# A change to a kernel

A Trainium2 kernel in raw Bass. Each change is traced through the code before it is run; then its result is given, and at the end why.

## The inputs

From the reference program:

~~~python
D_MODEL = 2048
BATCH = 1
SEQ = 256
DEPTH = 1
GRID_W = 64
CTX_LEN = 256
MIX_W = D_MODEL
GDN_W = MIX_W // 2
HYENA_W = MIX_W - GDN_W
GDN_HEADS = 8
GDN_HEAD_DIM = GDN_W // GDN_HEADS
GDN_CONV = 5
GDN_CHUNK = 64
HYENA_CONV = 3
HYENA_EMB = 33
HYENA_FILTER_W = 64
HYENA_DECAY_TARGET = 1e-2
HYENA_FAST_PCT = 0.3
HYENA_SLOW_PCT = 1.5
D_FF = ((8 * D_MODEL // 3 + 255) // 256) * 256
EPS = 1e-6
COL_K = 0
COL_V = COL_K + GDN_W
COL_Q = COL_V + GDN_W
COL_BETA = COL_Q + GDN_W
COL_Z = COL_BETA + 4 * GDN_HEADS
COL_HY = COL_Z + GDN_W
IN_COLS = COL_HY + 3 * HYENA_W
kernel_name = "hybrid_gdn_hyena_prefix_dit_block"
~~~

The reference program's inputs, by name, type and shape:

~~~text
x: float32 [1, 256, 2048]
c: float32 [1, 2048]
ctx: float32 [1, 256, 2048]
c_ctx: float32 [2048]
w_mod: float32 [1, 2048, 12288]
b_mod: float32 [1, 12288]
norm_pre_mix: float32 [1, 2048]
norm_post_mix: float32 [1, 2048]
norm_pre_ffn: float32 [1, 2048]
norm_post_ffn: float32 [1, 2048]
w_in: float32 [1, 2048, 7200]
conv_qkv: float32 [1, 5, 3072]
a_log: float32 [1, 2, 8]
dt_bias: float32 [1, 2, 8]
gdn_norm: float32 [1, 128]
conv_hy: float32 [1, 3, 3072]
conv_hy_b: float32 [1, 3072]
filt_w1: float32 [1, 33, 64]
filt_b1: float32 [1, 64]
filt_freq1: float32 [1, 64]
filt_w2: float32 [1, 64, 64]
filt_b2: float32 [1, 64]
filt_freq2: float32 [1, 64]
filt_w3: float32 [1, 64, 64]
filt_b3: float32 [1, 64]
filt_freq3: float32 [1, 64]
filt_w4: float32 [1, 64, 2048]
hyena_bias: float32 [1, 1024]
w_out: float32 [1, 2048, 2048]
w_gate: float32 [1, 2048, 5632]
w_up: float32 [1, 2048, 5632]
w_down: float32 [1, 5632, 2048]
~~~

## The kernel

This version passes the check below. Parts that the changes do not touch are left out, as marked.

~~~python
from contextlib import ExitStack
import numpy as np
import concourse.bass as bass
from concourse import mybir
F32 = mybir.dt.float32
F32R = mybir.dt.float32r
BF16 = mybir.dt.bfloat16
I32 = mybir.dt.int32
ALU = mybir.AluOpType
ACT = mybir.ActivationFunctionType
P = 128
D = 2048
KT_N = D // P
SEQ = 256
TOK = 512
# ... lines 16 to 29 left out
TILE = 2048
ORDER = ((2, 3, 0, 1), (3, 2, 1, 0))
# ... lines 32 to 34 left out
class Phase:
    def __init__(self, name, n, iters, raw=None, split=None, joined=False, loads=None):
        self.name, self.n, self.iters, self.joined = name, n, iters, joined
        self.loads = loads or [1] * n
        self.raw = raw or [j % RAW_SLOTS for j in range(n)]
        self.split = split or [j % SPLIT_SLOTS for j in range(n)]
class Stream:
    def __init__(self, phases):
        self.phases, base = {p.name: p for p in phases}, 0
        raw, split = [], []
# ... lines 45 to 51 left out
    def tile(self, p, i, j):
        return p.base + p.n * i + j
# ... lines 54 to 66 left out
    def at(self, t):
        p = next(p for p in reversed(list(self.phases.values())) if t >= p.base)
        return p, (t - p.base) // p.n, (t - p.base) % p.n
    def refill(self, p, i, j):
        if isinstance(i, int):
            t = self.tile(p, i, j)
            return [self.at(u) for u in range(t + 1, min(t + 4, self.total)) if self.release[u] == t]
        found = None
        for n in range(p.iters if p.joined else p.iters - 1):
            t = self.tile(p, n, j)
            ahead = [u - t for u in range(t + 1, min(t + 4, self.total)) if self.release[u] == t]
            if found is None:
                found = ahead
            if found != ahead:
                raise ValueError(f"{p.name}: tile {j} is followed by {found} and {ahead}")
        return [(p, i + (j + a) // p.n, (j + a) % p.n) for a in found]
    def landed(self, p, i, j):
        s = p.raw[j]
        before = sum(1 for t in range(p.base) if self.raw[t] == s)
        loads = [n if r == s else 0 for n, r in zip(p.loads, p.raw)]
        return 16 * (before + sum(loads) * i + sum(loads[:j + 1]))
def levels_mask():
    i, j = np.arange(CH)[:, None], np.arange(CH)[None, :]
    return np.stack([((i // (2 * s)) == (j // (2 * s))) & ((i // s) % 2 == 1) & ((j // s) % 2 == 0) for s in LEVELS])
def host_constants():
    f = np.float32
    i, j = np.arange(P)[:, None], np.arange(P)[None, :]
    c = {}
    m = levels_mask()
    pairs = m | m.transpose(0, 2, 1)
    blocks = np.stack([np.where((i // s) % 2 == 0, i >= j, i <= j) for s in LEVELS[1:]])
# ... lines 98 to 104 stand in the diff
    tile = lambda a: a.astype(f).reshape(2, P, SEQ).transpose(1, 0, 2)
    c["c_dft"] = np.stack([tile(C), tile(S), tile(C.T / SEQ), tile(-S.T / SEQ)], axis=1).copy()
    t32 = np.arange(SEQ, dtype=f)
    t01 = (t32 / f(SEQ - 1)).astype(f)
    bands = (EMB - 1) // 2
    freqs = np.linspace(1e-4, bands - 1, bands, dtype=f)
    ang = (f(2.0 * np.pi / SEQ) * t32[:, None] * freqs[None, :]).astype(f)
    z = np.concatenate([t01[:, None], np.cos(ang), -np.sin(ang)], axis=-1).astype(f)
# ... lines 113 to 119 stand in the diff
    ctx = ExitStack()
    with ctx:
        base0 = (nc.sbuf_base + 63) // 64 * 64
        KB = 1024
        def at(name, kb, shape, dt=F32):
            return nc.alloc_sbuf_tensor_at(name, shape, dt, offset=base0 + int(kb * KB))
        def sem(name):
            return ctx.enter_context(nc.semaphore(name))
        hh = at("h_hi", 0, [P, KT_N, TOK], F32R)
        hl = at("h_lo", 32, [P, KT_N, TOK], F32R)
# ... lines 130 to 139 stand in the diff
        modc = at("mod", 128, [P, 2, 96])
        bmod = at("bmod", 128.75, [P, 96])
        taps = at("taps", 129.125, [P, HEADS, 15])
# ... lines 143 to 146 left out
        hv = [at(f"head_vectors{u}", kb, [P, 7 * NCHUNK * 2]) for u, kb in enumerate((131, 205.0625))]
# ... lines 148 to 173 left out
        att, bS, vt = ([at(f"{n}{d}", G0_ + 34 + 2 * q + d, [P, 2, P]) for d in range(2)] for q, n in enumerate(("attn", "S", "v_new")))
# ... lines 175 to 177 left out
        trir = at("triangles", 205.75, [P, 2, P], F32R)
        bMr, bYr, bDTr, bDr = (at(n, G0_ + 1 + 2 * q, [P, NCHUNK, P], F32R)
                               for q, n in ((1, "g_f_hi"), (2, "g_b_lo"), (3, "g_f_lo"), (4, "g_b_hi")))
# ... lines 181 to 201 stand in the diff
        hb0 = at("hy_bias", 36, [1, HY_CH])
        fw = at("filter_w", 40, [P, 3 * FW + 2 * HY_CH])
        ab = at("taps_sum_diff", 48, [P, 2, 2, HY_CH])
# ... lines 205 to 211 stand in the diff
        pp = [[at(f"prod{part}{f}", kb, [P, HY_CH]) for f, kb in enumerate(kbs)]
              for part, kbs in enumerate(((162.0625, 166.0625), (170.0625, 179.0625)))]
        hyt = at("hy_products", 175.0625, [P, 2, 2, SEQ])
# ... lines 215 to 234 left out
        dss = at("down_sumsq", 21.0625, [P, 4, 2])
        rdiag = at("rms_diagonal", 20, [P, 2, P])
        res = at("result", 48, [P, KT_N, SEQ])
# ... lines 238 to 244 stand in the diff
        Fa0 = Phase("ffa0", 4, 1, [2, 0, 1, 2], [0, 2, 1, 0])
        Fa, Fb = Phase("ffa", 4, 5, RAW_OF_4, [1, 0] * 2), Phase("ffb", 4, 16, RAW_OF_4, [1, 0] * 2)
        DN_TILES = FF_T // 4
        DN = Phase("down", 44, 1, split=[1, 0] * 22, loads=[2 if q in (2, 5, 8) else 1 for q in range(DN_TILES)] * 4)
        st = Stream([GA, H0, Hf, H, HT, W0, W, Fa0, Fa, Fb, DN])
        st.plan()
        N_CONST, N_HEAD_CONST = 2, 6
        in_order = lambda a, p, first: (A[a], [first + j for j in range(p.n)], p.n)
# ... lines 253 to 259 left out
        DNK = 11
        kri_d = nc.dram_tensor("k_re_im_spilled", (P, KT_N, SEQ), F32, kind="Internal").ap()
        landed = [sem(f"raw_landed{s}") for s in range(RAW_SLOTS)]
        hi_ready, lo_ready, w_used = sem("w_hi_ready"), sem("w_lo_ready"), sem("w_tile_used")
        head_consts_in = sem("head_consts_in")
        c_in, consts_in, res_in, stored = sem("c_in"), sem("consts_in"), sem("res_in"), sem("stored")
        x_in = [sem(f"x_in{j}") for j in range(4)]
        cs_ready, cs_act, xsq_done, xsum_done, xn_done = sem("c_ready"), sem("c_act"), sem("x_squared"), sem("x_summed"), sem("x_normed")
        xsq_used, xsum_rows = sem("x_sq_used"), sem("x_sum_rows")
        mod_landed = [sem(f"mod_landed{s}") for s in range(len(mraw))]
        lev_in, rates_in, rates_pe, win_ready = sem("lev_in"), sem("window_rates_in"), sem("window_rates_spread"), sem("window_ready")
        mod_used, rows_out, rows_t, mod_cols = sem("mod_tile_used"), sem("mod_rows_out"), sem("mod_rows_t"), sem("mod_cols")
        mpiece_landed, mtile_landed, dpiece_landed = ([sem(f"mod_{n}_landed{s}") for s in range(c)]
                                                      for n, c in (("head", 3), ("out", 2), ("down", 4)))
        first_landed, first_used = [sem(f"mod_first_landed{j}") for j in range(4)], sem("mod_first_used")
        mtile_done, macc_used = sem("mod_late_piece_done"), sem("mod_sum_used")
        scal_ready, hx_ready, h_hi, h_lo = sem("scales_ready"), sem("h_ctx_scaled"), sem("h_hi_ready"), sem("h_lo_ready")
# ... lines 277 to 283 left out
        filt_in, filt_in2, fl_pe, fl_act, fl_dve = (sem("filter_mlp_in"), sem("filter_in"), sem("filter_pe"), sem("filter_act"),
                                                    sem("filter_dve"))
        filt_pad, filt_in_w = sem("filter_rows_padded"), sem("filter_inner_weights_in")
        kri_out, kri_in, dft_in = sem("k_re_im_stored"), sem("k_re_im_back"), sem("dft_back")
# ... lines 288 to 304 left out
        def wait_step(e, s, kind, h, name):
# ... lines 306 to 317 left out
        def w_sp(e, d, h, name):
            wait_step(e, scan_pe[d], "sp", h, name)
# ... lines 320 to 329 left out
        def tile_number(p, i, j):
            return st.tile(p, i, j) - 1
# ... lines 332 to 348 left out
        IDN, TRI, ONES = sq[:, 0], (sq[:, 1], sq[:, 2]), sq[:, 3]
        hvv = [t[:].rearrange("p (t c d) -> p t c d", t=7, c=NCHUNK) for t in hv]
        BETA, HALF_BETA, EG, NEG_BETA_EG, E_REM, E_LAST, BETA_GAP = range(7)
# ... lines 352 to 373 left out
        def split_hi(e, p, i, j):
            e.wait_ge(landed[p.raw[j]], st.landed(p, i, j))
            e.copy(whi[p.split[j]][:], raw[p.raw[j]][:]).then_inc(hi_ready, 1)
        def split_lo(e, p, i, j):
            e.wait_ge(hi_ready, st.tile(p, i, j) + 1)
            e.tensor_tensor(wlo[p.split[j]][:], raw[p.raw[j]][:], whi[p.split[j]][:].bitcast(F32),
                            ALU.subtract).then_inc(lo_ready, 1)
        def refill(e, split, p, i, j):
            e.wait_ge(w_used, st.tile(p, i, j) + 1)
            for u in st.refill(p, i, j):
                split(e, *u)
        def tile_done(e, p, i, j):
            e.wait_ge(w_used, st.tile(p, i, j) + 1)
        def tile_ready(e, p, i, j):
            e.wait_ge(hi_ready, st.tile(p, i, j) + 1)
            e.wait_ge(lo_ready, st.tile(p, i, j) + 1)
# ... lines 390 to 510 left out
        def uh_pe(pe, h, taps):
            pe.wait_ge(taps_done, taps)
            for t in range(2):
# ... lines 514 to 522 stand in the diff
            for k in range(k0, k1):
                last = mm3(pe, b[:, :n], p.split[j], k, hh[:, k, :n], hl[:, k, :n], k == 0, k == KT_N - 1)
            if k1 == KT_N:
                last.then_inc(w_used, 1)
        def filter_mlp_pe(pe, l):
            if l:
                pe.wait_ge(fl_act, l)
                pe.wait_ge(filt_in_w, 16 * 2)
            else:
                pe.wait_ge(filt_in, 16 * 3)
            w, x = (fw[0:FW, l * FW:(l + 1) * FW], fm[0:FW, 0]) if l else (fw[0:EMB, 0:FW], fm[0:EMB, 3])
            pe.matmul(G[3][0:FW, 0:SEQ], w, x, start=True, stop=True).then_inc(fl_pe, 1)
        def filter_taps_pe(pe, s):
            t, n = s // 4, s % 4
            if s == 0:
                pe.wait_ge(fl_act, 3)
# ... lines 539 to 544 left out
        def filter_dft_pe(pe, q, t):
            part, f, n = q // 4, (q // 2) % 2, q % 2
            if t == 0:
                if q == 0:
                    pe.wait_ge(fl_dve, 12)
                if q >= 3:
                    pe.wait_ge(fl_act, q + 1)
# ... lines 552 to 579 left out
        def first_out_piece(pe, j, q):
# ... lines 581 to 591 left out
            if q == 3:
                last.then_inc(w_used, 1)
        def gates_pe(pe, slot):
# ... lines 595 to 599 left out
            elif slot == 3:
# ... lines 601 to 603 left out
                pe.matmul(G[2][:, 0:64], ONES, gt[:, :, :], start=True, stop=True).then_inc(gates_t, 1)
# ... lines 605 to 658 left out
        def _(pe):
            def chunk(m, *between):
                for j in range(4):
                    t = 4 * m + j
                    s = MOD_SLOT[t]
# ... lines 664 to 674 stand in the diff
            def rows_to_columns(m):
                pe.wait_ge(rows_out, m + 1)
                if m:
                    pe.wait_ge(mod_cols, m)
                for b in range(4):
                    last = pe.matmul(G[1][:, b * 2:(b + 1) * 2], rows[:, b * P:(b + 1) * P], sel[:], start=True, stop=True)
                last.then_inc(rows_t, 1)
            def gates_part(k0, k1):
                if k0 == 0:
                    tile_ready(pe, GA, 0, 0)
                for k in range(k0, k1):
                    pe.wait_ge(h_lo, k + 1)
                    last = mm3(pe, G[2][:, :TOK], GA.split[0], k, hh[:, k, :], hl[:, k, :], k == 0, k == KT_N - 1)
                return last
# ... lines 689 to 695 stand in the diff
                pe.matmul(G[2][:, :], ONES, rr[:, 2], start=True, stop=True).then_inc(xsum_done, 1)
            def mlp(l):
                filter_mlp_pe(pe, l)
            def taps_(s0, s1):
                for s in range(s0, s1):
                    filter_taps_pe(pe, s)
            def spectrum(n):
                filter_dft_pe(pe, n // 2, n % 2)
            def first_chunk(j):
                pe.wait_ge(first_landed[j], 16)
                for kk in range(4):
# ... lines 707 to 746 stand in the diff
            last.then_inc(rows_t, 1)
            head_pe(pe, Hf, 0, 0, 0, 0)
            for i in range(H.iters):
# ... lines 750 to 752 left out
            def out_tile(j):
# ... lines 754 to 757 left out
                last.then_inc(w_used, 1)
                sum_squares(j + 1, (j + 1) % 2, False)
            def sum_squares(m, u, first, last=False):
                pe.wait_ge(wo_sq, m + 1)
                pe.matmul(G[0][:, :SEQ], ONES, osq[:, u], start=first, stop=last).then_inc(wo_sum, 1)
# ... lines 763 to 777 left out
            for k in range(KT_N):
                pe.wait_ge(s2_sq, k // 4 + 1 if k < 12 else k - 8)
                pe.matmul(G[3][:, :SEQ], ONES, xsq2[:, k % 8], start=(k == 0), stop=(k == KT_N - 1)).then_inc(s2_sum, 1)
# ... lines 781 to 785 left out
            def ff_tiles(p, i, m0, j0=0):
                for j in range(j0, 4):
# ... lines 788 to 792 left out
                    last.then_inc(w_used, 1)
            tile_ready(pe, Fa0, 0, 1)
            pe.wait_ge(ff_act, 1)
            for k in range(KT_N):
                pe.wait_ge(h2_lo, k + 1)
                for j in range(2):
                    last = mm_pair(pe, O[j], Fa0.split[j], k, h2[:, k], h2h[:, k], k == 0, k == KT_N - 1)
                    if k == KT_N - 1:
                        last.then_inc(w_used, 1)
# ... lines 802 to 806 left out
            for i in range(DN.iters):
                for j in range(DN.n):
# ... lines 809 to 823 left out
                    last.then_inc(w_used, 1)
# ... lines 825 to 885 left out
        def scan_act_(act, h, u, step):
# ... lines 887 to 893 left out
            for d in BOTH:
                w_sp(act, d, h, f"z{n}")
                if n < 3:
                    act.activation(vs[d][:], F[d][:, at_chunk(0)], ACT.Copy,
                                   scale=hvv[u][:, E_REM, ORDER[d][n], d:d + 1]).then_inc(scan_act[d], 1)
                if n >= 2:
                    act.copy(vt[d][:, 1], F[d][:, at_chunk(0)]).then_inc(scan_act[d], 1)
        def uh_act(act, h):
            act.wait_ge(uh_t, h + 1)
            act.copy(utok[:, :, bass.ds(h * P, P)], OO[:, 2 * P:4 * P].rearrange("p (t n) -> p t n", t=2)).then_inc(uh_out, 1)
        def filter_sin(act, l):
            act.wait_ge(fl_dve, l + 1)
            act.activation(fm[0:FW, 0], fm[0:FW, 1], ACT.Sin).then_inc(fl_act, 1)
        def filter_evac(act, q):
            part, f, n = q // 4, (q // 2) % 2, q % 2
            act.wait_ge(fl_pe, 12 + q)
            act.copy(kri_f[part][:, f, 2 * n:2 * n + 2], G[3 + q % 3][:, :].rearrange("p (c n) -> p c n", c=2)).then_inc(fl_act, 1)
        @block.scalar
        def _(act):
            act.dma_start(fw[0:EMB, 0:FW], A["filt_w1"]).then_inc(filt_in, 16)
# ... lines 914 to 931 stand in the diff
                if m:
                    act.wait_ge(rows_t, m)
                act.copy(rows[:], mod_bank(m)[:, :]).then_inc(rows_out, 1)
            def h_part(i):
                act.wait_ge(scal_ready, i + 1)
                for k in range(4 * i, 4 * i + 4):
                    act.activation(xc[:, k, 0:SEQ], xc[:, k, 0:SEQ], ACT.Identity, bias=modc[:, 0, k:k + 1],
                                   scale=scal[:, 0, 0, k:k + 1])
                act.drain()
                for k in range(4 * i, 4 * i + 4):
                    act.wait_ge(hx_ready, k + 1)
# ... lines 943 to 981 stand in the diff
            act.activation(gb[32:48, 0], G[2][32:48, :TOK], ACT.Identity, bias=small[32:48, 1:2])
            act.activation(small[32:48, 4:5], small[32:48, 0:1], ACT.Exp)
            act.drain()
            act.activation(gb[32:48, 1], gb[32:48, 0], ACT.Abs)
            act.drain()
            act.activation(gb[32:48, 1], gb[32:48, 1], ACT.Exp, scale=-1.0)
            act.drain()
            act.activation(gb[32:48, 1], gb[32:48, 1], ACT.Ln, bias=1.0).then_inc(gates_act, 1)
            def evac_qkv(p, i, j, h, t, middle):
                tile_done(act, p, i, j)
                if t:
                    act.wait_ge(taps_done, taps_count(h - 1, t - 1))
# ... lines 994 to 1000 stand in the diff
            def evac_z(p, i, j, h):
                tile_done(act, p, i, j)
                wait_count(act, zs_done, h)
                act.copy(zbuf[:], O[p.split[j]][:, :SEQ]).then_inc(evac, 1)
            def z_tanh_(p, i, j, h):
                act.wait_ge(evac, tile_number(p, i, j) + 1)
                w_ov(act, h - 1, "mix")
                act.activation(zs[:], zbuf[:], ACT.Tanh, scale=0.5).then_inc(z_tanh, 1)
            def evac_hy(p, i, j, taps_before, dst, middle, bias):
# ... lines 1010 to 1013 left out
                act.activation(dst, o, ACT.Identity, scale=middle, bias=bias).then_inc(evac, 1)
            def conv_tanh(h, t):
# ... lines 1016 to 1018 left out
                act.activation(th[:, 0:n], silu[t][:], ACT.Tanh, scale=0.5).then_inc(tanh_st, 1)
            def gates_act2():
                act.wait_ge(gates_dve, 4)
                act.activation(tabs[:, 4:6], tabs[:, 4:6], ACT.Exp)
# ... lines 1023 to 1038 stand in the diff
                def rp():
                    if not (isinstance(g, int) and g == 0):
                        act.wait_ge(w_used, st.tile(p, i, j0))
                        split_hi(act, p, i, j0 + 1)
                def mc():
                    act.drain()
                    act.copy(mct[:].unsqueeze(1), taps[:, bass.ds(g + 1, 1), 2:15:5])
                    act.copy(hmct[:, 0:3].unsqueeze(1), hytaps[:, bass.ds(g, 1), 1:9:3])
# ... lines 1047 to 1074 left out
            def tail_act():
# ... lines 1076 to 1103 left out
                def mh_(h0, h1):
                    w_ov(act, h1 - 1, "mix")
                    tile_done(act, HT, 0, HT.n - 1)
                    act.copy(mh[:, h0:h1], mixf[:, h0:h1]).then_inc(mix_hi, 1)
                def yh(c):
                    tile_done(act, HT, 0, HT.n - 1)
                    act.wait_ge(hy_y, c + 1)
                    act.copy(mh[:, 8 + 2 * c:10 + 2 * c], x0[:, 2 * c:2 * c + 2]).then_inc(y_hi, 1)
                act.wait_ge(w_used, st.tile(HT, 0, 0))
# ... lines 1113 to 1122 left out
            act.wait_ge(kri_out, 32)
# ... lines 1124 to 1128 left out
            def out_act(p, j, m):
# ... lines 1130 to 1133 left out
                act.activation(osq[:, j % 2], O[j % 2][:, :SEQ], ACT.Square).then_inc(wo_sq, 1)
                act.sem_inc(wo_free, 1)
            def root_guess(summed, sums):
                act.wait_ge(summed, KT_N)
                act.activation(r2[:, 0], sums[:, :SEQ], ACT.Ln, bias=small[:, 9:10], scale=1.0 / D).then_inc(r_ln, 1)
                act.drain()
                act.activation(r2[:, 0], r2[:, 0], ACT.Exp, scale=-0.5).then_inc(r_exp, 1)
            def out_last(j):
# ... lines 1142 to 1144 left out
                act.activation(osq[:, j], O[j][:, :SEQ], ACT.Square).then_inc(wo_sq, 1)
# ... lines 1146 to 1153 left out
            def res_squares(k0, k1):
                act.wait_ge(post1, k1)
                if k1 > 8:
                    act.wait_ge(s2_sum, k1 - 8)
                act.activation(xsq2[:, k0 % 8:(k1 - 1) % 8 + 1], xres[:, k0:k1], ACT.Square).then_inc(s2_sq, 1)
# ... lines 1159 to 1184 left out
            def ff_act_(p, i, m0):
                for u in range(2):
# ... lines 1187 to 1189 left out
                    act.copy(gs[:, u], gate[:, SEQ:]).then_inc(ff_half, 1)
# ... lines 1191 to 1194 left out
                    act.copy(uh[:, u], up[:, SEQ:]).then_inc(ff_half, 1)
                    refill(act, split_hi, p, i, 2 * u + 1)
                    act.wait_ge(ff_act, m + 3)
                    act.copy(fhi[:, bass.ds(m, 1), :], fa[:, u:u + 1]).then_inc(ff_hi, 1)
# ... lines 1199 to 1203 left out
            for i in range(DN.iters):
                for j in range(DN.n):
                    n, q = DN_GROUP(i, j)
                    refill(act, split_hi, DN, i, j)
                    if q == DN_TILES - 1:
                        for t in range(2):
# ... lines 1210 to 1212 left out
                            act.activation(dsq[:, t], b[:, :], ACT.Square, accum_out=dss[:, n, t:t + 1]).then_inc(dn_sq, 1)
# ... lines 1214 to 1217 left out
        mulv, addv, subv = ALU.mult, ALU.add, ALU.subtract
# ... lines 1219 to 1394 left out
        def _(v):
# ... lines 1396 to 1409 left out
            def mod_columns(m):
                c0 = 4 * (m // 2) + 16 * (m % 2)
                v.wait_ge(rows_t, m + 1)
                v.tensor_tensor(modc[:, :, c0:c0 + 4], G[1][:, 0:8].rearrange("p (b q) -> p q b", q=2),
                                bmod[:, c0:c0 + 4].unsqueeze(1).broadcast_to([P, 2, 4]), addv).then_inc(mod_cols, 1)
            def h_scales(i):
                v.drain()
                for s_ in range(2):
                    last = v.scalar_tensor_tensor(out=scal[:, s_, 0, 4 * i:4 * i + 4], in0=modc[:, s_, 16 + 4 * i:20 + 4 * i],
                                                  scalar=1.0, in1=vec[:, 0, 4 * i:4 * i + 4], op0=addv, op1=mulv)
                last.then_inc(scal_ready, 1)
                v.drain()
                for k in range(4 * i, 4 * i + 4):
                    v.tensor_scalar(xc[:, k, SEQ:TOK], xc[:, k, SEQ:TOK], scal[:, 1, 0, k:k + 1], modc[:, 1, k:k + 1],
                                    mulv, addv).then_inc(hx_ready, 1)
            def h_rest(i):
                for k in range(4 * i, 4 * i + 4):
                    v.wait_ge(h_hi, k + 1)
                    v.tensor_tensor(hl[:, k], xc[:, k], hh[:, k].bitcast(F32), subv).then_inc(h_lo, 1)
# ... lines 1429 to 1434 left out
            mod_columns(0)
            v.wait_ge(xsum_done, 1)
            v.tensor_scalar(rr[:, 1], G[2][:, :], 1.0 / D, EPS, mulv, addv)
# ... lines 1438 to 1464 stand in the diff
            v.tensor_scalar(gb[0:16, 0], gb[0:16, 0], 0.5, 0.5, mulv, addv)
            v.scalar_tensor_tensor(out=gb[32:48, 1], in0=gb[32:48, 0], scalar=0.0, in1=gb[32:48, 1], op0=ALU.max, op1=addv)
            v.drain()
            v.tensor_scalar(gb[32:48, 0], gb[32:48, 1], small[32:48, 4:5], -1.0, mulv, mulv).then_inc(gates_dve, 1)
# ... lines 1469 to 1471 left out
            def conv_qkv(p, i, j, t, taps_):
                v.wait_ge(evac, tile_number(p, i, j) + 1)
                n = silu[t].shape[1]
                conv(v, silu[t][:], pre[:, 0:n], lambda q: taps_[:, 5 * t + q:5 * t + q + 1], KW).then_inc(taps_done, 1)
# ... lines 1476 to 1490 left out
            def gates_dve2(slot):
# ... lines 1492 to 1507 left out
                elif slot == 5:
# ... lines 1509 to 1511 left out
                    v.tensor_scalar(tabs[:, HALF_BETA], tabs[:, BETA], 0.5, None, mulv)
                    v.tensor_tensor(tabs[:, BETA_GAP, :, 0:HEADS], tabs[:, BETA, :, 0:HEADS], tabs[:, BETA, :, HEADS:], subv)
                    v.memset(tabs[:, BETA_GAP, :, HEADS:], 0.0)
# ... lines 1515 to 1521 stand in the diff
                    conv_silu(0, t)
                    if t == 0:
                        gates_dve2(5)
                v.wait_ge(lev_in, 16)
                v.wait_ge(rows_t, 9)
                v.tensor_tensor(modc[:, 0, 48:52], G[4][:, 0:8:2], bmod[:, 48:52], addv)
            def head_dve(p, i, j0, g, u):
                def re(t):
                    refill(v, split_lo, p, i, j0 + t)
                def rp():
                    if not (isinstance(g, int) and g == 0):
                        v.wait_ge(w_used, st.tile(p, i, j0))
# ... lines 1534 to 1569 left out
            def tail_dve():
# ... lines 1571 to 1613 left out
                v.wait_ge(w_used, st.tile(HT, 0, 0))
# ... lines 1615 to 1628 left out
            v.wait_ge(kri_out, 32)
# ... lines 1630 to 1638 left out
            def split_half(s):
                p, i, j = third_ff
                v.wait_ge(hi_ready, st.tile(p, i, j) + 1)
# ... lines 1642 to 1670 left out
            def h2_rms(k0, k1):
                v.wait_ge(h2_s, k0 // 4 + 1)
                v.tensor_tensor(h2f[:, k0:k1], h2f[:, k0:k1], mid(r2[:, 0], k1 - k0), mulv).then_inc(h2_f, k1 - k0)
# ... lines 1674 to 1686 left out
            split_half(1).then_inc(lo_ready, 1)
# ... lines 1688 to 1743 left out
        def _(g):
# ... lines 1745 to 1753 left out
            g.dma_start(fw[0:FW, FW:2 * FW], A["filt_w2"]).then_inc(filt_in_w, 16)
            g.dma_start(fw[0:FW, 2 * FW:3 * FW], A["filt_w3"]).then_inc(filt_in_w, 16)
            g.dma_start(vec[:], A["norms_t"]).then_inc(consts_in, 16)
            g.dma_start(bmod[:], A["b_mod_t"]).then_inc(consts_in, 16)
            g.wait_ge(lo_ready, 1)
            g.wait_ge(mod_used, 32)
            g.dma_start(small[32:48, 0:1], A["a_log_t"]).then_inc(head_consts_in, 16)
            g.dma_start(small[32:48, 1:2], A["dt_bias_t"]).then_inc(head_consts_in, 16)
            g.dma_start(taps[:], A["conv_qkv_t"]).then_inc(head_consts_in, 16)
            g.dma_start(hytaps[:], A["conv_hy_t"]).then_inc(head_consts_in, 16)
# ... lines 1764 to 1774 stand in the diff
                head_load(2 * i + 2, 0)
            w_ov(g, HEADS - 1, "mix")
            by_pairs = A["w_mod_t"].rearrange("(c g) p (h f) -> g h p c f", g=4, h=2)
# ... lines 1778 to 1789 left out
        def _(sp):
            def load(p, i, j):
                n = st.free(st.raw, p, i, j)
                if n is not None:
                    sp.wait_ge(lo_ready, n)
                if p is DN:
                    n, q = DN_GROUP(i, j)
                    rows_ = A["w_down_t"].rearrange("(g n b) p f -> g p n b f", n=4, b=4)[n]
                    to = raw[p.raw[j]][:].rearrange("p (n k f) -> p n k f", n=4, k=4)
                    k0 = 4 * q
                    while k0 < 4 * q + 4:
                        k1 = min(4 * q + 4, k0 // DNK * DNK + DNK)
                        sp.dma_start(to[:, :, k0 - 4 * q:k1 - 4 * q],
                                     rows_[:, :, k0 // DNK, k0 % DNK * P:(k0 % DNK + k1 - k0) * P].rearrange("p n (k f) -> p n k f", f=P))\
                            .then_inc(landed[p.raw[j]], 16)
                        k0 = k1
                    return
                    return
                a, first, step = src[p.name]
                sp.dma_start(raw[p.raw[j]][:], a[step * i + first[j]]).then_inc(landed[p.raw[j]], 16)
            def stream(p):
                if p.iters <= 2:
                    for i in range(p.iters):
                        for j in range(p.n):
                            if p is HT and j == 4:
                                sp.wait_ge(macc_used, HEADS - 1)
                                sp.dma_start(dft[:], A["c_dft"]).then_inc(dft_in, 16)
                                tile_done(sp, H, 2, 7)
                                sp.wait_ge(kri_out, 32)
                                sp.dma_start(kri, kri_d).then_inc(kri_in, 16)
                            if p is W and j == 2:
                                sp.wait_ge(hy_b, 4)
                            if p is Fa0 and j == 2:
                                tile_done(sp, HT, 0, HT.n - 1)
                                sp.wait_ge(hy_p, 8)
                                sp.dma_start(xres[:], A["xres_t"]).then_inc(res_in, 16)
                            load(p, i, j)
                else:
                    with sp.Fori(0, p.iters) as i:
                        for j in range(p.n):
                            load(p, i, j)
            def mod_load(t):
                s = MOD_SLOT[t]
# ... lines 1833 to 1855 stand in the diff
                sp.dma_start(kri_d[:, 8 * part:8 * part + 8], kri_f[part][:].rearrange("p f c n -> p (f c) n")).then_inc(kri_out, 16)
            for p in (Hf, H, HT, W0):
                stream(p)
            stream(W)
            j = W.n - 1
            sp.wait_ge(landed[W.raw[j]], st.landed(W, 0, j))
            for p in (Fa0, Fa, Fb, DN):
                stream(p)
            for m in range(KT_N):
                sp.wait_ge(fin, m + 1)
                sp.dma_start(out[m], res[:, m]).then_inc(stored, 16)
            sp.wait_ge(stored, 16 * KT_N)
# ... lines 1868 to 1927 left out
~~~

## The check

Each version is built for the chip and then run in the instruction-level simulator with its race detector on. The run must end, and the outputs must be finite and agree with the reference within bounds. A version can fail by a data race, a semaphore race, a deadlock, NaN or inf, wrong values, a read of memory that it has not written, or a refusal by the build. The simulator fills memory that was never written with NaN and refuses most reads of bytes that still belong to an earlier tile. The race detector takes semaphore waits and drains, with what follows from them, as order. Queue order serves between TensorE's matmuls and transposes, except in the row-tile case below; on another engine it does not order a compute instruction's write after an earlier compute instruction's read, whatever the distance. It also counts as data races, when nothing orders them, two engines on one PSUM bank and 32-partition quadrant, reads included; two matmuls from different row tiles of one tiling mode into one bank and quadrant; and two Pool instructions in which different Q7 cores both read or both write the same 16 partitions, the cores being counted from each operand's start partition. A wait on an engine's compute instruction covers its earlier compute instructions. Most reads of SBUF or PSUM bytes last written under another tensor's name are refused, padding included.

## Change 1, to the kernel above

~~~diff
--- before.py
+++ after.py
@@ -98,7 +98,7 @@
     masks = np.concatenate([pairs, blocks]).transpose(1, 0, 2).astype(f)
     halves = (masks.view(np.uint32) >> 16).astype(np.uint16)
     c["c_lev"] = np.ascontiguousarray(halves).view(np.float32)
-    c["c_sq"] = np.stack([i == j, i <= j, i >= j, np.ones((P, P), bool)]).transpose(1, 0, 2).astype(f).copy()
+    squares = np.stack([i == j, i <= j, i >= j, np.ones((P, P), bool)]).transpose(1, 0, 2).astype(f).reshape(P, 4 * P)
     t = np.arange(SEQ, dtype=np.float64)[:, None]
     w = 2 * np.pi * (np.arange(SEQ, dtype=np.float64)[None, :] + 0.5) / (2 * SEQ)
     C, S = np.cos(t * w), np.sin(t * w)
@@ -113,7 +113,7 @@
     c["c_pos"] = z.T.copy()
     hi, lo = np.log(1e-2) / 0.3, np.log(1e-2) / 1.5
     deltas = np.abs(np.linspace(lo, hi, HY_CH, dtype=f))
-    c["c_times"] = (-t01).reshape(2, P).T.copy()
+    c["c_sq"] = np.concatenate([squares, (-t01).reshape(2, P).T], axis=1).astype(f).copy()
     c["c_rates"] = deltas.reshape(1, HY_CH).copy()
     return c
 def build(nc, A, out):
@@ -130,10 +130,11 @@
         raw = [at(f"w_raw{s}", 64 + 8 * s, [P, TILE]) for s in range(RAW_SLOTS)]
         whi = [at(f"w_hi{s}", 88 + 8 * s, [P, TILE], F32R) for s in range(SPLIT_SLOTS)]
         wlo = [at(f"w_lo{s}", 104 + 8 * s, [P, TILE], F32R) for s in range(SPLIT_SLOTS)]
-        whi.append(at("w_hi_extra", 156, [P, TILE], F32R))
-        wlo.append(at("w_lo_extra", 132, [P, TILE], F32R))
+        whi += [at("w_hi_extra", 156, [P, TILE], F32R), at("w_hi_front", 188, [P, TILE], F32R)]
+        wlo += [at("w_lo_extra", 132, [P, TILE], F32R), at("w_lo_front", 80, [P, TILE], F32R)]
         lev = at("lev", 120, [P, 13, P], BF16)
-        sq = at("squares", 124, [P, 4, P])
+        sqt = at("squares", 124, [P, 4 * P + 2])
+        sq = sqt[:, 0:4 * P].rearrange("p (s n) -> p s n", s=4)
         tabs = at("tabs", 126, [P, 7, NCHUNK, 2 * HEADS])
         gt = at("g_tok", 123.25, [P, NCHUNK, 2 * HEADS])
         vec = at("vectors", 127.75, [P, 4, KT_N])
@@ -181,21 +182,21 @@
         rqe = at("q_scales", 205.3125, [P, 4])
         ssb = at("sumsq_o", 205.375, [P, 4, 2])
         xc = at("xc", 156, [P, KT_N, TOK])
-        xsq = at("x_sq", 188, [P, 4, TOK])
+        xsq = [at(f"x_sq{u}", kb, [P, 4, TOK]) for u, kb in enumerate((188, 148))]
         rr = at("rms", 192, [P, 3, TOK])
         rows = at("mod_rows", 198, [P, TOK])
         cpad = at("c_padded", 201.0625, [P, KT_N, 32])
         sel = at("row_select", 203.0625, [P, 2])
-        mraw = [at(f"w_mod_raw{s}", kb, [P, TILE]) for s, kb in enumerate((88, 104, 96, 112, 64, 72, 140, 188, 24))]
-        mraw_h = [at(f"w_mod_raw_h{j}", kb, [P, TILE]) for j, kb in enumerate((80, 164, 172, 180))]
-        MOD_SLOT = [0, 1, 2, 3, 4, 5, 0, 1, 2, 3] + [4, 5, 6, 0, 1] * 3 + [7, 5, 6, 8, 7, 5, 6]
+        mraw = [at(f"w_mod_raw{s}", kb, [P, TILE]) for s, kb in enumerate((88, 104, 96, 112, 64, 72, 140, 188, 24, 148))]
+        mraw_h = [at(f"w_mod_raw_h{j}", kb, [P, TILE]) for j, kb in enumerate((164, 172, 180, 148))]
+        MOD_SLOT = [0, 1, 2, 3, 4, 5, 6, 0, 1, 2, 3, 4, 5, 9, 6, 4, 5, 9, 6, 4, 5, 7, 8, 6, 4, 8, 6, 4, 8, 5, 4, 6]
         macc_h = at("w_mod_sum_h", 80, [P, 512])
         mpiece_h = [at(f"w_mod_piece_h{s}", 82 + 2 * s, [P, 512]) for s in range(3)]
         macc_o = at("w_mod_sum_o", 148, [P, 4, 512])
         mtile_o = [at(f"w_mod_tile_o{s}", 188 + 8 * s, [P, TILE]) for s in range(2)]
         macc_d = at("w_mod_sum_d", 22, [P, 512])
         mpiece_d = [at(f"w_mod_piece_d{s}", 24 + 2 * s, [P, 512]) for s in range(4)]
-        gb = at("gate_rows", 188, [P, 3, TOK])
+        gb = at("gate_rows", 158.0625, [P, 2, TOK])
         filt = at("filt", 8, [P, 2, 2 * HY_CH])
         dft_f = at("dft_front", 24, [P, 2, 2, SEQ])
         fm = at("filter_mlp", 28, [P, 4, SEQ])
@@ -205,7 +206,6 @@
         kri_f = [at(f"k_re_im_front{part}", kb, [P, 2, 4, SEQ]) for part, kb in enumerate((132, 148))]
         win = at("window", 80, [P, 2, HY_CH])
         wrates = at("window_rates", 32, [1, HY_CH])
-        wtimes = at("window_times", 0, [P, 2])
         fv = at("filter_v", 207.0625, [FW, 8])
         kri = at("k_re_im", 32, [P, KT_N, TOK])[:, :, SEQ:]
         dft = at("dft", 80, [P, 4, 2, SEQ])
@@ -238,7 +238,7 @@
         G = [ctx.enter_context(nc.psum_tensor(f"g{i}", [P, 512], F32)) for i in range(6)]
         O = [ctx.enter_context(nc.psum_tensor(f"o{i}", [P, 512], F32)) for i in range(2)]
         GA = Phase("gates", 1, 1, [2], [1])
-        H0, Hf = Phase("head0", 3, 1, [0, 1, 0]), Phase("heads_first", 6, 1, [1, 0] * 3, [1, 0] * 3)
+        H0, Hf = Phase("head0", 3, 1, [2, 1, 0], [0, 3, 0]), Phase("heads_first", 6, 1, [1, 0] * 3, [1, 0] * 3)
         H = Phase("heads", 12, 3, [1, 0] * 6, [1, 0] * 6, joined=True)
         HT = Phase("heads_tail", 11, 1, [1, 0] * 5 + [1], [1, 0] * 5 + [1])
         W0, W = Phase("out0", 2, 1), Phase("out", 14, 1)
@@ -514,9 +514,9 @@
                 last = pe.transpose(OO[:, at_chunk(2 + t)], cx1[:, at_chunk(t)], IDN)
             last.then_inc(uh_t, 1)
         def mod_bank(m):
-            return O[1] if m % 2 else O[0] if m < 4 else G[0]
+            return G[3] if m == 7 else O[1] if m % 2 else O[0] if m < 4 else G[0]
         def head_piece(pe, p, i, j, kind, k0, k1):
-            n, b = TOK if kind in "kv" else SEQ, O[p.split[j]]
+            n, b = TOK if kind in "kv" else SEQ, O[p.split[j] % 2]
             if k0 == 0:
                 tile_ready(pe, p, i, j)
                 wait_count(pe, evac, tile_number(p, i, j) - 1)
@@ -664,11 +664,13 @@
                     pe.wait_ge(mod_landed[s], 16 * MOD_SLOT[:t + 1].count(s))
                     if j == 0 and m >= 2:
                         pe.wait_ge(rows_out, m - 1)
+                    if t == 28:
+                        pe.wait_ge(fl_act, 11)
                     for kk in range(4):
                         last = pe.matmul(mod_bank(m)[32 * kk:32 * kk + 32, :], cpad[:, 4 * j + kk],
                                          mraw[s][:, kk * 512:(kk + 1) * 512], start=(j == 0), stop=(j == 3))
                     last.then_inc(mod_used, 1)
-                    if j == 1 and m:
+                    if j == 0 and m:
                         rows_to_columns(m - 1)
                     if j < len(between):
                         between[j]()
@@ -689,7 +691,7 @@
             def squares(j):
                 pe.wait_ge(xsq_done, j + 1)
                 for kk in range(4):
-                    last = pe.matmul(G[0][32 * kk:32 * kk + 32, :], ONES[:, 0:32], xsq[:, kk], start=(j == 0), stop=(j == 3))
+                    last = pe.matmul(G[0][32 * kk:32 * kk + 32, :], ONES[:, 0:32], xsq[j % 2][:, kk], start=(j == 0), stop=(j == 3))
                 last.then_inc(xsq_used, 1)
             def squares_sum():
                 pe.wait_ge(xsum_rows, 1)
@@ -707,40 +709,52 @@
                     last = pe.matmul(G[5][32 * kk:32 * kk + 32, :], cpad[:, 4 * j + kk], mraw_h[j][:, kk * 512:(kk + 1) * 512],
                                      start=(j == 0), stop=(j == 3))
                 last.then_inc(first_used, 1)
-            pe.wait_ge(c_in, 32)
-            pe.wait_ge(rates_in, 32)
-            for n in range(2):
-                last = pe.matmul(G[1 + n][:, :], ONES[0:1, :], wrates[:, n * 512:(n + 1) * 512], start=True, stop=True)
-            last.then_inc(rates_pe, 1)
             def spin(n):
                 for _ in range(n):
-                    pe.matmul(G[5][:, :], ONES, sq[:].rearrange("p s n -> p (s n)"), start=True, stop=True)
+                    pe.matmul(G[5][:, :], ONES, sqt[:, 0:4 * P], start=True, stop=True)
+            def rates():
+                pe.wait_ge(rates_in, 16)
+                for n in range(2):
+                    last = pe.matmul(G[1 + n][:, :], ONES[0:1, :], wrates[:, n * 512:(n + 1) * 512], start=True, stop=True)
+                last.then_inc(rates_pe, 1)
+            def spectra(n0, n1):
+                for n in range(n0, n1):
+                    spectrum(n)
+            def k_part(k0, k1):
+                head_piece(pe, H0, 0, 0, "k", k0, k1)
+            def v_part(k0, k1):
+                head_piece(pe, H0, 0, 1, "v", k0, k1)
+            def q_part(k0, k1):
+                head_piece(pe, H0, 0, 2, "q", k0, k1)
             pe.wait_ge(c_in, 32)
-            spin(8)
+            spin(4)
             mlp(0)
-            spin(6)
-            mlp(1)
+            rates()
             pe.wait_ge(cs_ready, 1)
-            chunk(0, lambda: (spin(4), mlp(2)), lambda: (spin(4), taps_(0, 3)), lambda: taps_(3, 8), lambda: squares(0))
-            chunk(1, lambda: squares(1), lambda: squares(2), lambda: squares(3), squares_sum)
-            for m in range(2, 6):
-                chunk(m, *(lambda n=n: spectrum(n) for n in range(4 * m - 8, 4 * m - 4)))
-            chunk(6, *(lambda k=k: gates_part(k, k + 2) for k in range(0, 8, 2)))
-            chunk(7, lambda: None, lambda: None, lambda: gates_part(8, 10), lambda: gates_part(10, 12))
+            chunk(0, lambda: (spin(2), mlp(1)), lambda: (spin(2), mlp(2)), lambda: (squares(0), taps_(0, 3)),
+                  lambda: (squares(1), taps_(3, 8)))
+            chunk(1, lambda: squares(2), lambda: (squares(3), squares_sum()))
+            chunk(2, lambda: spectra(0, 2), lambda: spectra(2, 3), lambda: spectra(3, 5), lambda: spectra(5, 6))
+            chunk(3, lambda: spectra(6, 8), lambda: spectra(8, 9), lambda: spectra(9, 11), lambda: spectra(11, 12))
+            chunk(4, lambda: spectra(12, 14), lambda: spectra(14, 16), lambda: gates_part(0, 2), lambda: gates_part(2, 4))
+            chunk(5, lambda: k_part(0, 2), lambda: k_part(2, 4), lambda: gates_part(4, 6), lambda: gates_part(6, 8))
+            chunk(6, lambda: k_part(4, 6), lambda: k_part(6, 8), lambda: gates_part(8, 10), lambda: gates_part(10, 12))
+            chunk(7, lambda: k_part(8, 10), lambda: k_part(10, 12), lambda: v_part(0, 2))
             rows_to_columns(7)
-            head_piece(pe, H0, 0, 0, "k", 0, 12)
+            v_part(2, 8)
             gates_part(12, KT_N).then_inc(w_used, 1)
-            head_piece(pe, H0, 0, 0, "k", 12, KT_N)
-            head_piece(pe, H0, 0, 1, "v", 0, 8)
+            k_part(12, KT_N)
+            v_part(8, KT_N)
+            first_chunk(0)
             gates_pe(pe, 1)
-            first_chunk(0)
-            head_piece(pe, H0, 0, 1, "v", 8, 12)
+            q_part(0, 4)
+            first_chunk(1)
             gates_pe(pe, 3)
-            first_chunk(1)
-            head_piece(pe, H0, 0, 1, "v", 12, KT_N)
+            q_part(4, 8)
             first_chunk(2)
+            q_part(8, 12)
             first_chunk(3)
-            head_piece(pe, H0, 0, 2, "q", 0, KT_N)
+            q_part(12, KT_N)
             pe.wait_ge(rows_out, 9)
             for b in range(4):
                 last = pe.matmul(G[4][:, b * 2:(b + 1) * 2], rows[:, b * P:(b + 1) * P], sel[:], start=True, stop=True)
@@ -914,18 +928,17 @@
             act.dma_start(fm[0:EMB, 3], A["c_pos"]).then_inc(filt_in, 16)
             act.dma_start(fv[:], A["filt_v"]).then_inc(filt_in, 16)
             act.dma_start(wrates[:], A["c_rates"]).then_inc(rates_in, 16)
-            act.dma_start(wtimes[:], A["c_times"]).then_inc(rates_in, 16)
             act.dma_start(fw[0:FW, 3 * FW:3 * FW + 2 * HY_CH], A["filt_w4"]).then_inc(filt_in2, 16)
+            for k in range(0, KT_N, 4):
+                act.dma_start(xc[:, k:k + 4], A["xc_t"][:, k:k + 4]).then_inc(x_in[k // 4], 16)
             act.dma_start(hb0[:], A["hyena_bias"]).then_inc(filt_in2, 16)
             act.dma_start(dft_f[:], A["c_dft"][:, 0:2]).then_inc(filt_in2, 16)
             act.wait_ge(c_in, 32)
             act.activation(cvec[:, 1], cvec[:, 0], ACT.Tanh, scale=0.5).then_inc(cs_act, 1)
-            for k in range(0, KT_N, 4):
-                act.dma_start(xc[:, k:k + 4], A["xc_t"][:, k:k + 4]).then_inc(x_in[k // 4], 16)
             act.wait_ge(rates_pe, 1)
             for t in range(2):
                 for n in range(2):
-                    last = act.activation(win[:, t, n * 512:(n + 1) * 512], G[1 + n][:, :], ACT.Exp, scale=wtimes[:, t:t + 1])
+                    last = act.activation(win[:, t, n * 512:(n + 1) * 512], G[1 + n][:, :], ACT.Exp, scale=sqt[:, 4 * P + t:4 * P + t + 1])
             last.then_inc(win_ready, 1)
             def rows_evac(m):
                 act.wait_ge(mod_used, 4 * m + 4)
@@ -943,39 +956,41 @@
                     act.copy(hh[:, k], xc[:, k]).then_inc(h_hi, 1)
             def squares(j):
                 act.wait_ge(x_in[j], 16)
-                if j:
-                    act.wait_ge(xsq_used, j)
-                act.activation(xsq[:], xc[:, 4 * j:4 * j + 4], ACT.Square).then_inc(xsq_done, 1)
+                if j >= 2:
+                    act.wait_ge(xsq_used, j - 1)
+                act.activation(xsq[j % 2][:], xc[:, 4 * j:4 * j + 4], ACT.Square).then_inc(xsq_done, 1)
             for l in range(3):
                 filter_sin(act, l)
             squares(0)
+            squares(1)
             rows_evac(0)
-            for j in range(1, 4):
-                squares(j)
+            squares(2)
+            squares(3)
             act.wait_ge(xsq_used, 4)
             act.activation(rr[:, 2], G[0][:, :], ACT.Copy, scale=1.0 / 32).then_inc(xsum_rows, 1)
             rows_evac(1)
             filter_evac(act, 0)
             filter_evac(act, 1)
             rows_evac(2)
+            split_hi(act, GA, 0, 0)
             filter_evac(act, 2)
+            h_part(0)
             filter_evac(act, 3)
+            filter_evac(act, 4)
             rows_evac(3)
-            h_part(0)
-            filter_evac(act, 4)
             filter_evac(act, 5)
-            rows_evac(4)
-            split_hi(act, GA, 0, 0)
-            h_part(1)
+            split_hi(act, H0, 0, 0)
             filter_evac(act, 6)
             filter_evac(act, 7)
+            h_part(1)
+            rows_evac(4)
             rows_evac(5)
+            act.wait_ge(mod_used, 22)
+            split_hi(act, H0, 0, 1)
             h_part(2)
             rows_evac(6)
-            split_hi(act, H0, 0, 0)
             rows_evac(7)
             h_part(3)
-            refill(act, split_hi, GA, 0, 0)
             act.wait_ge(gates_dve, 1)
             act.wait_ge(head_consts_in, 16 * N_HEAD_CONST)
             act.activation(gb[0:16, 0], G[2][0:16, :TOK], ACT.Tanh, scale=0.5)
@@ -994,7 +1009,7 @@
                 else:
                     wait_count(act, taps_done, taps_count(h - 2, 5))
                 w_ip(act, h - 1, "tok")
-                o, s = O[p.split[j]], 1 if t == 2 else 2
+                o, s = O[p.split[j] % 2], 1 if t == 2 else 2
                 view = o[:, :s * SEQ].rearrange("p (s n) -> p s n", s=s)
                 act.copy(pre[:, 0:s, 2:2 + SEQ], view)
                 act.activation(silu[t][:], view, ACT.Copy, scale=middle).then_inc(evac, 1)
@@ -1023,16 +1038,20 @@
                 act.activation(tabs[:, 3], tabs[:, 2], ACT.Exp)
                 act.activation(tabs[:, 2], tabs[:, 2], ACT.Exp).then_inc(gates_act, 1)
             def first_act():
+                act.wait_ge(w_used, st.tile(H0, 0, 0) + 1)
+                split_hi(act, H0, 0, 2)
                 for t in range(3):
-                    refill(act, split_hi, H0, 0, t)
+                    if t == 1:
+                        split_hi(act, Hf, 0, 0)
+                    elif t == 2:
+                        act.wait_ge(rows_t, 8)
+                        act.wait_ge(first_used, 4)
+                        act.copy(rows[:], G[5][:, :]).then_inc(rows_out, 1)
+                        refill(act, split_hi, H0, 0, t)
                     evac_qkv(H0, 0, t, 0, t, taps[:, 0, 5 * t + 2:5 * t + 3])
                     conv_tanh(0, t)
                     if t == 0:
                         gates_act2()
-                    if t == 1:
-                        act.wait_ge(rows_t, 8)
-                        act.wait_ge(first_used, 4)
-                        act.copy(rows[:], G[5][:, :]).then_inc(rows_out, 1)
             def head_act(p, i, j0, g, u):
                 def re(t):
                     refill(act, split_hi, p, i, j0 + t)
@@ -1438,27 +1457,32 @@
             v.drain()
             newton(v, rr[:, 0], rr[:, 1], rr[:, 2])
             mod_columns(1)
-            for k in range(KT_N):
-                v.tensor_tensor(xc[:, k], xc[:, k], rr[:, 0], mulv)
+            def x_normed(k0, k1):
+                for k in range(k0, k1):
+                    last = v.tensor_tensor(xc[:, k], xc[:, k], rr[:, 0], mulv)
+                return last
+            x_normed(0, 4)
+            h_scales(0)
+            x_normed(4, 8)
+            split_lo(v, GA, 0, 0)
             mod_columns(2)
-            h_scales(0)
             h_rest(0)
+            x_normed(8, KT_N).then_inc(xn_done, 1)
             mod_columns(3)
             h_scales(1)
+            split_lo(v, H0, 0, 0)
+            h_rest(1)
             mod_columns(4)
-            split_lo(v, GA, 0, 0)
-            h_rest(1)
             mod_columns(5)
             h_scales(2)
+            split_lo(v, H0, 0, 1)
             h_rest(2)
             mod_columns(6)
-            split_lo(v, H0, 0, 0)
             mod_columns(7)
             h_scales(3)
             h_rest(3)
             v.drain()
             v.memset(gb[0:48], 0.0).then_inc(gates_dve, 1)
-            refill(v, split_lo, GA, 0, 0)
             v.wait_ge(head_consts_in, 16 * N_HEAD_CONST)
             v.tensor_scalar(small[:, 3:4], small[:, 2:3], 0.5, None, mulv)
             v.wait_ge(gates_act, 1)
@@ -1515,7 +1539,10 @@
             def first_dve():
                 gates_dve2(1)
                 for t in range(3):
-                    refill(v, split_lo, H0, 0, t)
+                    if t < 2:
+                        split_lo(v, *((H0, 0, 2), (Hf, 0, 0))[t])
+                    else:
+                        refill(v, split_lo, H0, 0, t)
                     conv_qkv(H0, 0, t, t, taps[:, 0])
                     if t == 0:
                         gates_dve2(3)
@@ -1764,11 +1791,14 @@
             g.dma_start(hybias[:], A["conv_hy_b_t"]).then_inc(head_consts_in, 16)
             g.dma_start(small[:, 2:3], A["gdn_norm_t"]).then_inc(head_consts_in, 16)
             for j in range(4):
-                if j == 1:
-                    g.wait_ge(h_lo, KT_N)
+                if j < 2:
+                    g.wait_ge(h_lo, (8, KT_N)[j])
+                elif j == 3:
+                    g.wait_ge(kri_out, 32)
                 g.dma_start(mraw_h[j][:], A["w_mod_t"][48 + j]).then_inc(first_landed[j], 16)
             g.dma_start(lev[:].bitcast(F32), A["c_lev"]).then_inc(lev_in, 16)
             g.wait_ge(first_used, 4)
+            g.wait_ge(w_used, st.tile(H0, 0, 1) + 1)
             head_load(0, 0)
             with g.Fori(0, H.iters) as i:
                 head_load(2 * i + 1, 1)
@@ -1833,23 +1863,30 @@
                 before = [u for u in range(t) if MOD_SLOT[u] == s]
                 if before:
                     sp.wait_ge(mod_used, before[-1] + 1)
-                if t == 25:
-                    sp.wait_ge(scal_ready, 1)
-                elif t == 28:
+                if t == 13:
+                    sp.wait_ge(xsq_used, 4)
+                elif t == 21:
+                    sp.wait_ge(xn_done, 1)
+                elif t == 22:
                     sp.wait_ge(fl_act, 11)
+                elif t == 29:
+                    sp.wait_ge(lo_ready, 3)
                 sp.dma_start(mraw[s][:], A["w_mod_t"][4 * (t // 8) + 16 * (t // 4 % 2) + t % 4]).then_inc(mod_landed[s], 16)
             sp.dma_start(cvec[:, 0], A["c_t"]).then_inc(c_in, 16)
-            sp.dma_start(sq[:], A["c_sq"]).then_inc(c_in, 16)
+            sp.dma_start(sqt[:], A["c_sq"]).then_inc(c_in, 16)
+            sp.wait_ge(c_in, 32)
+            sp.wait_ge(filt_in, 16 * 3)
             for t in range(32):
                 mod_load(t)
-                if t == 15:
+                if t == 10:
                     sp.wait_ge(fl_dve, 11)
                     load(GA, 0, 0)
-                elif t == 25:
+                elif t == 17:
+                    load(H0, 0, 0)
+                elif t == 23:
                     sp.wait_ge(mod_used, 21)
-                    load(H0, 0, 0)
+                    load(H0, 0, 1)
             sp.wait_ge(mod_used, 31)
-            load(H0, 0, 1)
             load(H0, 0, 2)
             sp.wait_ge(fl_act, 11)
             for part in range(2):
~~~

### Trace

1. Diff, hunk by hunk.
- Constants: `c_times` is folded into `c_sq`, now 514 columns wide.
- SBUF: `whi[3]` at 188 and `wlo[3]` at 80; `sqt` at 124, 2056 bytes; `sq` becomes a view.
- SBUF: `xsq` becomes two buffers, 188 and 148; `mraw` gains slot 9 at 148; `mraw_h` moves to 164, 172, 180, 148; `MOD_SLOT` is new; `gb` moves to 158.0625; `wtimes` is removed.
- Phases: H0 takes raw [2,1,0] and split [0,3,0].
- PE: `mod_bank(7)` is G[3]; `O[p.split[j] % 2]`; `rows_to_columns(m - 1)` moves to j == 0; a `fl_act` wait at t = 28; the spectra, gates, k, v and q pieces are reordered.
- ACT: DMA order, squares on two buffers, split, evacuation and `h_part` order, `first_act`.
- DVE: `x_normed` in parts with `xn_done`; splits earlier.
- Pool: waits for `mraw_h`. SP: load points and waits (t = 13, 21, 22, 29), and waits on `c_in` and `filt_in`.

2. `sqt` is 514 × 4 = 2056 bytes from 124 KB, so its last 8 bytes lie at 126 KB, the start of `tabs`. Does that lose the times? The times are read only by the four Exp activations behind `rates_pe`; the gate tables are written much later. `spin` reads only `sqt[:, 0:4 * P]`, and PE, ACT and SP wait on `c_in` 32. This closes on the printed reads.

3. `xsq` on two buffers. `squares(2)` waits `xsq_used` 1 and rewrites buffer 0, and `squares(3)` waits `xsq_used` 2 and rewrites buffer 1. PE reads `xsq[j % 2]` after `xsq_done` j + 1. The first slot 9 load, t = 13, waits `xsq_used` 4. Closed.

4. H0 tile 1 writes `wlo[3]` at 80, over raw[2], which held H0 tile 0. Is the DVE read of raw[2] in `split_lo(v, H0, 0, 0)` ordered before that write? `h_scales(2)` stands between them and begins with `v.drain()`. Closed by that drain.

5. `whi[3]` at 188–196 overlaps `mraw[7]` and `rr`. t = 21 is slot 7 and waits `xn_done`, after the last read of `rr[:, 0]`. ACT waits `mod_used` 22, which covers the matmuls of t = 21, before `split_hi(act, H0, 0, 1)`. Closed.

6. PSUM. Chunk 5 uses O[1] and `k_part` uses O[0]. Chunk 7 uses G[3], behind `fl_act` 11 at t = 28, so all eight `filter_evac` reads are done. `v_part` uses O[3 % 2] = O[1], after chunk 7 has waited for `rows_out` 6, which is the evacuation of chunk 5. No bank clash here.

7. Does `rows_to_columns` at j == 0 deadlock? In chunk 4 it waits `rows_out` 4, that is `rows_evac(3)`, which needs `mod_used` 16 (chunk 3 finished). ACT reaches it after `filter_evac(4)`, which needs `fl_pe` 16, reached with spectrum 9 after t = 14. `h_part(0)` needs columns 0 and 1, handled by t = 8. The printed waits show no cycle.

8. Slot 9 lies at 148 and spans 8 KB, 148–156. Who else writes there? `kri_f` stays at `(132, 148)` with shape [P, 2, 4, SEQ], 2 × 4 × 256 × 4 = 8192 bytes, so `kri_f[1]` covers exactly the bytes of `mraw[9]`. `MOD_SLOT` counted by index: 0–6 are slots 0–6; 7–10 are 0,1,2,3; 11 is 4; 12 is 5; 13 is 9; 14 is 6; 15 is 4; 16 is 5; 17 is 9. Slot 9 is therefore loaded at t = 13 and t = 17.

9. When is `kri_f[1]` first written? By `filter_evac(act, 4)`: part = 1, f = 0, n = 0, so it writes `kri_f[1][:, 0, 0:2]`, 148–150 KB. Its waits: `fl_pe` 16, plus what ACT did before (`rows_evac(2)`, the GA split, `filter_evac(3)`, `h_part(0)`). Three mlp and eight taps make 11, so 16 is the fifth spectrum pair, n = 8 and 9. In chunk 3, n = 9 runs after t = 14.
The t = 13 matmuls are earlier on PE, so that first use is safe.

10. The second use, t = 17. SP waits only `sp.wait_ge(mod_used, before[-1] + 1)`, with before[-1] = 13, thus `mod_used` 14. Neighbouring loads wait for less or similar: t = 16 waits `mod_used` 13, t = 15 waits 12. The special waits are at t = 13, 21, 22 and 29; none is at 17. SP does not wait on `fl_act` until t = 22. So the DMA into 148–156 may start once t = 13's matmuls are done, while `filter_evac(4)` writes 148–150 with no wait on `mod_landed[9]` or on `mod_used` 18.

11. Does another path order the two? On the PE side, `rows_to_columns(3)` runs after t = 16 and waits `rows_out` 4. ACT issues `rows_evac(3)` after `filter_evac(4)`, so the evacuation always comes before the t = 17 matmuls. That does not order the DMA with the evacuation. It makes matters worse: if the DMA lands first, the evacuation overwrites part of the tile before PE reads it; if the evacuation is first, the DMA destroys `kri_f[1]` before its store at the end. The Trainium skill's DMA page gives completion semaphores as the ordering an author has for a DMA, and here no semaphore links the two writers.

12. Remaining places. `mraw_h[3]` at 148 waits `kri_out` 32, which guards the same bytes correctly. Slot 8 at 24, over `dft_f`, waits `fl_act` 11. Slot 5 at t = 29 waits `lo_ready` 3 (GA, H0 0, H0 1), which covers raw[1]. `gb` at 158.0625 lies inside `xc`; its memset follows `v.drain()` after `h_rest(3)`, whose `h_hi` waits cover ACT's reads. None of these adds a fault met earlier.

13. Weighing. The double use of 148 by `mraw[9]` at t = 17 and `kri_f[1]` at q = 4 is unordered on every schedule: a DMA write against an ACT write. The wrong bytes, or a read under another tensor's name (by PE at t = 17 or by the spill store), follow from it and come later than the second of the two writes. The forecast is a data race in SBUF, met around chunks 3 and 4.

Verdict before the run: it fails with a data race (chance of passing: 3 in 100).

### Result

The version failed with a data race.

~~~text
RaceCondition: Single-core race (core 0)
WRITE(k_re_im_front1_172) without proper synchronization with prior op WRITE(w_mod_raw9_147) that updates mod_landed9 to 32, but this WRITE only waited on mod_landed9 >= 16. The prior op is SDMA packets on HWDGE queue of SP (qSPDynamicHW) engines 0,1,2,3,4,5,6,7,8,9,10,11,12,13,14,15 (#20 on engine 0).
Prior Instruction I-13873 :  SP DMACopy wait:S[mod_tile_used]>=14 out=[dt.float32@w_mod_raw9_147_set:[[2048, 128], [1, 2048]]] in=[dt.float32@in_w_mod_t_set+2359296:[[2048, 128], [1, 2048]]] queue=qSPDynamicHW mode=Copy oob_is_err=True cce_op=AluOpType.bypass single_packet=False ant_dge_precooked=True  update:S[mod_landed9]+=16
Current Instruction I-7925 : ACT TensorCopy wait:S[filter_pe]>=16 out=[dt.float32@k_re_im_front1_172_set:[[2048, 128], [1, 512]]] in=[dt.float32@g4_set:[[512, 128], [1, 512]]]  update:S[filter_act]++1
~~~

## Trying a fix

Steps 8 to 11 hold the fault: the prior DMA, behind `mod_tile_used` 14, is t = 17, which raises `mod_landed9` to 32; the ACT copy behind `filter_pe` 16 is `filter_evac(act, 4)`, ordered only after slot 9's first load, 16. Tile 17 needs other bytes.

~~~diff
--- before.py
+++ after.py
@@ -190,5 +190,5 @@
         mraw = [at(f"w_mod_raw{s}", kb, [P, TILE]) for s, kb in enumerate((88, 104, 96, 112, 64, 72, 140, 188, 24, 148))]
         mraw_h = [at(f"w_mod_raw_h{j}", kb, [P, TILE]) for j, kb in enumerate((164, 172, 180, 148))]
-        MOD_SLOT = [0, 1, 2, 3, 4, 5, 6, 0, 1, 2, 3, 4, 5, 9, 6, 4, 5, 9, 6, 4, 5, 7, 8, 6, 4, 8, 6, 4, 8, 5, 4, 6]
+        MOD_SLOT = [0, 1, 2, 3, 4, 5, 6, 0, 1, 2, 3, 4, 5, 9, 6, 4, 5, 0, 6, 4, 5, 7, 8, 6, 4, 8, 6, 4, 8, 5, 4, 6]
         macc_h = at("w_mod_sum_h", 80, [P, 512])
         mpiece_h = [at(f"w_mod_piece_h{s}", 82 + 2 * s, [P, 512]) for s in range(3)]
@@ -980,4 +980,5 @@
             rows_evac(3)
             filter_evac(act, 5)
+            act.wait_ge(mod_used, 18)
             split_hi(act, H0, 0, 0)
             filter_evac(act, 6)
~~~

Slot 9 is left with t = 13, whose matmuls precede `filter_pe` 16. Slot 0 at 88 is free after t = 7 until `whi[0]` is written, and `mod_used` 18 now orders that write after tile 17's matmuls. PE reaches them needing only `rows_evac(3)` and `filter_evac(act, 3)`, both earlier on ACT, so no cycle appears. The counts follow from `MOD_SLOT`. The main risk is another fault of the large reordering, hidden so far, perhaps at left-out lines. Chance of passing: 77 in 100.

The patched version failed with a data race.

~~~text
PsumBankConflict: PSUM bank conflict (core 0): Activation READ(g2) and the earlier PE WRITE(g2) both use PSUM bank 2, partitions 0-31, and nothing orders them: the earlier instruction is PE instruction #322 and engine Activation is only synchronized with PE instructions through #292. Two engines may not access one 2048-byte PSUM bank within the same 32-partition quadrant at the same time, reads included and whether or not their bytes overlap (here partitions 0-127 on PE and 0-15 on Activation): the bank is one single-ported RAM per partition and the hardware does not arbitrate. On trn2 the NEFF runs to completion and NRT reports TRAINIUM_NC_ERROR_TYPE_PSUM_COLLISION (NRT_EXEC_COMPLETED_WITH_ERR, code 1004), a colliding read can return corrupted data and a colliding Activation or DVE write is mostly dropped; measured for every pairing of a PE write, an Activation read or write and a DVE read or write in one block, clean across quadrants and across banks. Order the two with a semaphore wait, or put them on different banks. (neuron-cc's scheduler fences such pairs, in a pass concourse d
~~~

### A second try, on top of the first

The first fault is gone; one it hid now shows. ACT's read of `g2`, partitions 0-15, is the gate Tanh of `G[2][0:16, :TOK]`; the prior write, PE #322, is a gates matmul. The last four k steps follow chunk 7 and `v_part(2, 8)` and raise `w_used` to 1. ACT last waits on PE through `mod_used` 32 in `rows_evac(7)`, before those steps, likely its #292. `gates_dve` 1 comes from the memset after `h_rest(3)`, which follows none of those steps, and `h_lo` feeds PE rather than following it. The change removed `refill(act, split_hi, GA, 0, 0)`, whose `w_used` 1 wait also guarded this read. The repair restores that wait alone, since the tile is already split. The same `refill` removed from DVE needs no substitute at the printed lines: DVE reads `gb` after `gates_act` 1. The message's tail is cut.

~~~diff
--- before.py
+++ after.py
@@ -995,4 +995,5 @@
             act.wait_ge(gates_dve, 1)
             act.wait_ge(head_consts_in, 16 * N_HEAD_CONST)
+            tile_done(act, GA, 0, 0)
             act.activation(gb[0:16, 0], G[2][0:16, :TOK], ACT.Tanh, scale=0.5)
             act.activation(gb[32:48, 0], G[2][32:48, :TOK], ACT.Identity, bias=small[32:48, 1:2])
~~~

`tile_done` waits for `w_used` 1, raised by the last gates matmul, so both ACT reads of `G[2]` follow every write of the group. PE gets there with `h_lo` 16 and the splits of H0 tiles 0 and 1, all behind work ACT has already issued, so no cycle arises. Later increments of `w_used` follow the counted one on PE. What remains is a further hidden fault in the first head or at left-out lines. Chance of passing: 80 in 100.

The patched version passed the check.

The passing run bears out both repairs; the patched version was not run on a chip. The patch cures both faults. It gives up some of ACT's freedom to split H0 tile 0 before tile 17's matmuls. `filter_evac(act, 4)` behind `rows_evac(3)` and `mod_used` 18 would also serve. "needing only" is false: `rows_to_columns(3)` also waits `mod_cols` 3. "last waits on PE through `mod_used` 32" overlooks `h_part(3)`: its `scal_ready` 4 carries `rows_t` 8, the likelier #292.

## Why change 1 failed

The rule is in the message: a write needs synchronization with an earlier DMA's write to the same bytes, such as a wait for that DMA's full increment. The DMA page of the Trainium skill says the same of the completion semaphore. Before the change no `mraw` slot lay on `kri_f[1]`'s bytes.

A chip would be harmed. The evacuation precedes the t = 17 matmuls, so whichever write comes second damages either the weight tile or the spectrum.

The second fault's rule: two engines on one PSUM bank and quadrant need an order, reads included.

The trace in hindsight. The forecast was right. Steps 8 to 11 decided it and hold; the first message shows the same pair of writes and the same waits. One omission: step 6 took up O and G[3] only, and no step followed the wait removed with `refill(act, split_hi, GA, 0, 0)`. The trace named no second fault, and the second run showed one there: ACT reached G[2] behind `gates_dve` and `head_consts_in`, the latter covering `mod_used` 32 but not `gates_part(12, KT_N)`. The patched version moves tile 17 off the bytes of `kri_f[1]` and supplies the order for G[2].

To carry over. When a buffer slot is reused in a new load order, check each use, not only the first, against every other name on those bytes. When a helper call is removed, list the waits it carried.
